# A change to a kernel

A Trainium2 kernel in Tile. Each change is traced through the code before it is run; then its result is given, and at the end why.

## The inputs

From the reference program:

~~~python
D_MODEL = 1024
BATCH = 1
SEQ = 1024
DEPTH = 1
DEC_BATCH = 8
DEC_SEQ = 8
PAST_LEN = 8192
PAGE_SIZE = 128
N_META = 16
CONV_W = 4
CHUNK = 64
LRU_W = 256
LRU_BLOCKS = 4
LRU_BD = LRU_W // LRU_BLOCKS
LRU_C = 8.0
ML_H = 4
ML_D = 96
ML_W = ML_H * ML_D
GLA_H = 4
GLA_DK = 48
GLA_DV = 96
GLA_KW = GLA_H * GLA_DK
GLA_VW = GLA_H * GLA_DV
GLA_RANK = 16
GLA_TAU = 16.0
MIX_W = LRU_W + ML_W + GLA_VW
IN_SIZES = (LRU_W, LRU_W, ML_W, ML_W, GLA_KW, GLA_KW, GLA_VW, GLA_VW, GLA_RANK)
D_IN = 2 * LRU_W + 2 * ML_W + 2 * GLA_KW + 2 * GLA_VW + GLA_RANK
D_FF = 2816
EPS = 1e-6
kernel_name = 'hymba_style_rglru_mlstm_gla_macaron_step'
_first_inputs = setup_inputs
_narrow_inputs = setup_inputs
~~~

The reference program's inputs, by name, type and shape:

~~~text
x_prompt: float32 [1, 1024, 1024]
x_sample: float32 [8, 8, 1024]
state_lru_h: float32 [1, 8, 256]
state_lru_conv: float32 [1, 8, 3, 256]
state_mlstm_C: float32 [1, 8, 4, 96, 96]
state_mlstm_n: float32 [1, 8, 4, 96]
state_mlstm_m: float32 [1, 8, 4]
state_mlstm_conv: float32 [1, 8, 3, 384]
state_gla_S: float32 [1, 8, 4, 48, 96]
meta_tokens: float32 [16, 1024]
ffn1_norm_g: float32 [1, 1024]
ffn1_w1: float32 [1, 1024, 2816]
ffn1_w3: float32 [1, 1024, 2816]
ffn1_w2: float32 [1, 2816, 1024]
mix_norm_g: float32 [1, 1024]
w_in: float32 [1, 1024, 2448]
lru_conv_w: float32 [1, 4, 256]
lru_conv_b: float32 [1, 256]
lru_wa: float32 [1, 4, 64, 64]
lru_ba: float32 [1, 256]
lru_wx: float32 [1, 4, 64, 64]
lru_bx: float32 [1, 256]
lru_lambda: float32 [1, 256]
ml_conv_w: float32 [1, 4, 384]
ml_conv_b: float32 [1, 384]
ml_wq: float32 [1, 4, 96, 96]
ml_wk: float32 [1, 4, 96, 96]
ml_wv: float32 [1, 4, 96, 96]
ml_w_if: float32 [1, 1152, 8]
ml_b_if: float32 [1, 8]
ml_norm_g: float32 [1, 384]
ml_skip: float32 [1, 384]
gla_w_up: float32 [1, 16, 192]
gla_b_up: float32 [1, 192]
gla_norm_g: float32 [1, 384]
w_out: float32 [1, 1024, 1024]
ffn2_norm_g: float32 [1, 1024]
ffn2_w1: float32 [1, 1024, 2816]
ffn2_w3: float32 [1, 1024, 2816]
ffn2_w2: float32 [1, 2816, 1024]
final_norm_g: float32 [1024]
~~~

## The kernel

This version passes the check below. Parts that the changes do not touch are left out, as marked.

~~~python
from contextlib import ExitStack
import concourse.bass as bass
import concourse.tile as tile
from concourse import mybir
from concourse._compat import with_exitstack
F32 = mybir.dt.float32
F32R = mybir.dt.float32r
BF16 = mybir.dt.bfloat16
I32 = mybir.dt.int32
AF = mybir.ActivationFunctionType
OP = mybir.AluOpType
AX = mybir.AxisListType
PSUM = bass.MemoryType.PSUM
D = 1024
FF = 2816
NFB = FF // 128
T = 1104
EPS = 1e-6
NB = [336, 384, 384]
OFF = [0, 336, 720]
CHUNKS = [[(0, 80), (80, 128), (208, 128)], [(0, 128), (128, 128), (256, 128)], [(0, 128), (128, 128), (256, 128)]]
NSEG = 8
GELU_C = 0.7978845608028654
BOOST = 2500
WO = (5, 7)
FIN0 = 4
@with_exitstack
def tile_step(ctx, tc, A, O):
    nc = tc.nc
    V, S, G, PE = nc.vector, nc.scalar, nc.gpsimd, nc.tensor
    cst = ctx.enter_context(tc.tile_pool(name="cst", bufs=1))
    big = ctx.enter_context(tc.tile_pool(name="big", bufs=1))
    wp = ctx.enter_context(tc.tile_pool(name="wp", bufs=3))
    psum = {}
    def psum_phase(ph, name, na, ny, ns=1):
        psum["a"] = ph.enter_context(tc.tile_pool(name=name + "a", bufs=na, space=PSUM, reuse_waits="tile"))
        if ny:
            psum["y"] = ph.enter_context(tc.tile_pool(name=name + "y", bufs=ny, space=PSUM, reuse_waits="tile"))
            psum["s"] = ph.enter_context(tc.tile_pool(name=name + "s", bufs=ns, space=PSUM, reuse_waits="tile"))
    def pa(name):
        return psum["a"].tile([128, 512], F32, tag="a", name=name)
    def py(name):
        return psum["y"].tile([128, 512], F32, tag="y", name=name)
    def ps(name):
        return psum["s"].tile([128, 512], F32, tag="s", name=name)
    def C(shape, name, dt=F32):
        return cst.tile(shape, dt, tag=name, name=name)
    def sel(out, pattern, op, base, cm, fill=0.0):
        G.affine_select(out, out, pattern=pattern, compare_op=op, fill=fill, base=base, channel_multiplier=cm)
# ... lines 50 to 56 left out
    row = {}
    vec = C([128, 128], "vec")
    g1 = C([128, 8], "g1")
    def vc(nm, k=0, p=128):
        if nm == "ffn1_norm_g":
            return g1[:, k : k + 1]
        c = row[nm] + k
        return vec[0:p, c : c + 1]
    def K(shape, name, dt=F32):
        return cst.tile(shape, dt, tag=name, name=name)
# ... lines 67 to 70 left out
    def slot(i):
        return tuple(big.tile([128, 8, NB[i]], F32R, tag=f"{kind}{i}", name=f"{kind}{i}") for kind in ("sh", "sl"))
    cols, cuts = list(NB), list(CHUNKS)
    def split(hi, lo, x):
        S.copy(hi, x)
        V.tensor_tensor(lo, x, hi.bitcast(F32), OP.subtract)
    def rsq(tp, v, p, n, tag=""):
        y = tp.tile([128, 4], F32, tag="rsy" + tag, name="rsy")[:p, :n]
        a = tp.tile([128, 4], F32, tag="rsa" + tag, name="rsa")[:p, :n]
        V.tensor_scalar(a.bitcast(I32), v.bitcast(I32), 1, None, OP.arith_shift_right)
        V.tensor_scalar(y.bitcast(I32), a.bitcast(I32), -1.0, float(0x5F3759DF), OP.mult, OP.add)
        for _ in range(3):
            V.tensor_tensor(a, y, y, OP.mult)
            V.scalar_tensor_tensor(a, a, -0.5, v, OP.mult, OP.mult)
            V.scalar_tensor_tensor(y, a, 1.5, y, OP.add, OP.mult)
        return y
    def xsplit(X, b, k, gname):
        n = cols[b]
        if k == 0:
            slots[b] = slot(b)
        hi, lo = slots[b]
        S.mul(hi[:, k, :n], X[:, k, :n], vc(gname, k))
        V.scalar_tensor_tensor(
            lo[:, k, :n], X[:, k, :n], vc(gname, k), hi[:, k, :n].bitcast(F32), OP.mult, OP.subtract
        )
    sums = {}
    def square(tp, X, b, k):
        n = cols[b]
        if k == 0:
            sums[b] = tp.tile([128, 384], F32, tag="acc", name="acc", bufs=2)[:, :n]
            S.activation(sums[b], X[:, 0, :n], AF.Square)
        else:
            s = tp.tile([128, 384], F32, tag="sq", name="sq")[:, :n]
            S.activation(s, X[:, k, :n], AF.Square)
            G.tensor_tensor(sums[b], sums[b], s, OP.add)
    def rstd(tp, b, ss=None):
        v = tp.tile([128, 4], F32, tag="rsv", name="rsv")
# ... lines 108 to 119 left out
    def rstd_bc(tp, b, ss=None):
        n = cols[b]
        y = rstd(tp, b, ss)
        q = ps("rbp")
        for j, (o, m) in enumerate(cuts[b]):
            d = tp.tile([128, 128], F32, tag="dg", name="dg")
            V.tensor_scalar(d[:m, :m], ident[:m, :m], y[:m, j : j + 1], None, OP.mult)
            PE.matmul(q[:, o : o + m], ones[:m, :], d[:m, :m], start=True, stop=True)
        rb[b] = big.tile([128, n], F32, tag=f"rb{b}", name=f"rb{b}")
        S.copy(rb[b], q[:, :n])
    rb = {}
    def wload(*parts, shape=[128, 8, 128]):
        raw = wp.tile(shape, F32, tag="raw", name="wraw")
        for c, w, src in parts:
            if src is None:
                G.memset(raw[:, :, c : c + w], 0.0)
            else:
                nc.sync.dma_start(raw[:, :, c : c + w], src)
        hi = wp.tile(shape, F32R, tag="whi", name="whi")
        lo = wp.tile(shape, F32R, tag="wlo", name="wlo")
        split(hi, lo, raw)
        return hi, lo
    def gemm3(p, w, x, ks, wsl, xsl):
        i, tot = 0, 3 * len(ks)
        for ww, xx in ((w[0], x[0]), (w[0], x[1]), (w[1], x[0])):
            for k in ks:
                PE.matmul(p, wsl(ww, k), xsl(xx, k), start=i == 0, stop=i == tot - 1)
                i += 1
    def wunit(w, f):
        return wload((0, 128, w.rearrange("(k p) f -> p k f", p=128)[:, :, f * 128 : f * 128 + 128]))
    def ffn(tp, X, w1, w3, w2, done, first=None, start=None):
        GRP = 2
        for f0 in range(0, NFB, GRP):
            hs = {}
            for f in range(f0, f0 + GRP):
                u1, u3 = first if first and f == 0 else (wunit(w1, f), wunit(w3, f))
                for b in range(3):
# ... lines 157 to 162 left out
                    t1 = tp.tile([128, 384], F32, tag="w0", name="t1")[:, :n]
                    t3 = tp.tile([128, 384], F32, tag="w1", name="t3")[:, :n]
                    h = tp.tile([128, 384], F32, tag="w2", name="h")[:, :n]
# ... lines 166 to 170 left out
                    hh = tp.tile([128, 384], F32R, tag=f"hh{f - f0}{b}", name="hh", bufs=1)
                    hl = tp.tile([128, 384], F32R, tag=f"hl{f - f0}{b}", name="hl", bufs=1)
# ... lines 173 to 197 left out
    def w_out(b, out):
        n, t0 = NB[b], 16 if b == 0 else 0
        for d in range(8):
            u = wload((0, 128, wo[:, :, d * 128 : d * 128 + 128]))
            p = pa("pwo")
            gemm3(p[:, t0:n], u, ys[b], range(8), lambda w, k: w[:, k, :], lambda x, k: x[:, k, t0:n])
            out(b, d, p[:, t0:n])
    PIECES = {
# ... lines 206 to 210 left out
    def kslots(h):
        return sorted({(kb, h - kb) for kb, *_ in PIECES[h]})
    def mix(ph):
        psum_phase(ph, "p2", 2, 0)
        pools = {
            k: ph.enter_context(tc.tile_pool(name="p2" + k, bufs=n, space=PSUM, reuse_waits="tile"))
            for k, n in (("m", 2), ("n", 1), ("g", 1), ("h", 1), ("x", 1))
        }
        def bank(k):
            return lambda name: pools[k].tile([128, 512], F32, tag=k, name=name)
        pm, pn2, pg1, pg2, px = (bank(k) for k in "mnghx")
        me = ph.enter_context(tc.tile_pool(name="me", bufs=1, reuse_waits="tile"))
        mt = ph.enter_context(tc.tile_pool(name="mt", bufs=2, reuse_waits="tile"))
        def U(shape, tag, bufs=None, dt=F32):
            pool = me if tag in ("stg", "um", "gr", "cm", "sm", "vx", "num0", "o0", "qf0", "vt0", "qe0", "klT0", "vx0") else mt
            return pool.tile(shape, dt, tag=tag, name=tag, bufs=bufs)
        def TT(p=128, n=384):
            return U([128, 388], "t", 4)[:p, :n]
        def T4(e=96):
            return U([128, 388], "t", 4)[:, : 4 * e].rearrange("p (h e) -> p h e", h=4)
        def GT(p=128, n=384):
            return U([128, 388], "tg", 3)[:p, :n]
        def G4(e=96):
            return U([128, 388], "tg", 3)[:, : 4 * e].rearrange("p (h e) -> p h e", h=4)
# ... lines 235 to 239 left out
        md = tc.dram_tile([4, T], F32, name="m_minus_b")
        def unit(nm, i, banks=(pa, pa, pa)):
            c0 = {"ur": 0, "gr": 256, "um": 512, "z": 896, "qk": 1280, "v": 1664, "g": 2048}[nm]
            if nm == "qk":
# ... lines 244 to 279 left out
        def pieces(b):
            if b:
                return [(lambda d: d[:, 0:384], lambda e, j: e[:, j : j + 384])]
            return [
                (lambda d: d[:, 0:16], lambda e, j: e[:, j : j + 16]),
                (
                    lambda d: d[:, 16:80].rearrange("p (s r) -> p s r", r=8),
                    lambda e, j: e[:, 19:107].rearrange("p (s r) -> p s r", r=11)[:, :, j : j + 8],
                ),
                (lambda d: d[:, 80:336], lambda e, j: e[:, 107 + j : 363 + j]),
            ]
        def conv(b, dst, e, wn, kstep, k, bn):
            for do, eo in pieces(b):
                S.activation(do(dst), eo(e, 0), AF.Identity, scale=vc(wn, k), bias=vc(bn, k))
                for j in range(1, 4):
                    V.scalar_tensor_tensor(do(dst), eo(e, j), vc(wn, kstep * j + k), do(dst), OP.mult, OP.add)
# ... lines 296 to 362 left out
        def mprep(b):
# ... lines 364 to 408 left out
            for j, (o, m) in enumerate(CHUNKS[b]):
                if m == 80:
                    V.tensor_scalar(rows[32:36, 0:16], bb[:, 0:16], -1.0, None, OP.mult)
                    V.tensor_tensor(
                        rows[32:36, 16:80].rearrange("p (s r) -> p s r", r=8),
                        m0s[:, :, None].to_broadcast([4, 8, 8]),
                        bb[:, 16:80].rearrange("p (s r) -> p s r", r=8),
                        OP.subtract,
                    )
                else:
# ... lines 419 to 427 left out
        def m1(b, j):
            o, m = CHUNKS[b][j]
            to = OFF[b] + o
            rows = rowst[b]
            cm = U([128, 3, 128], "cmc", 2)
            nc.sync.dma_start(cm[:, :, :m], zd["cm"][:, :, to : to + m])
# ... lines 434 to 439 left out
            for kb in range(3):
                PE.matmul(
                    p[:m, kb * 96 : kb * 96 + 192], um[:, kb, :m], wvS[:, kb].rearrange("p s c -> p (s c)"),
                    start=kb == 0, stop=kb == 2, skip_group_check=True,
                )
            S.copy(v1[:m, :, 0:96], p[:m, 0:384].rearrange("p (h c) -> p h c", h=4))
            pT = pm("pT")
            PE.transpose(pT[:m, 0:68], rows[0:68, o : o + m], ident[:68, :68])
            gt, et = U([128, 4], "gt"), U([128, 36], "et0" if m == 80 else "et")
            V.tensor_copy(gt[:m], pT[:m, 0:4])
            S.activation(et[:m], pT[:m, 32:68], AF.Exp)
            w = U([128, 4, 128], "wP", 2)
            a = md[:, to : to + m]
            nc.sync.dma_start(w[:m, :, :m], bass.AP(tensor=a.tensor, offset=a.offset, ap=[[0, m]] + list(a.ap)))
            for h in range(4):
                S.activation(w[:m, h, :m], w[:m, h, :m], AF.Exp, scale=-1.0, bias=gt[:m, h : h + 1])
            sel(w[:m, :, :m], [[0, 4], [1, m]], OP.is_ge, 0, -1)
            if m == 80:
# ... lines 458 to 460 left out
            for t, wt in ((kf, wkS), (q, wqS)):
                p = pm("pq").rearrange("p (h t) -> p h t", h=4)
                for h in range(4):
                    ks = kslots(h)
                    for i, (kb, sl) in enumerate(ks):
                        PE.matmul(
                            p[:96, h, :m], wt[:, kb, sl, 0:96], cm[:, kb, :m], start=i == 0, stop=i == len(ks) - 1
                        )
                S.copy(t[:, :, :m], p[:96, :, :m])
            p = pm("pkT")
            for h in range(4):
                PE.transpose(p[:m, h * 96 : h * 96 + 96], kf[:, h, :m], ident[:96, :96])
            S.copy(kT[:m], p[:m, 0:384].rearrange("p (h c) -> p h c", h=4))
            pS = pm("pS").rearrange("p (h t) -> p h t", h=4)
            for h in range(4):
                PE.matmul(pS[:m, h, :m], kf[:, h, :m], q[:, h, :m], start=True, stop=True)
            wk = U([128, 4], "wk")[:m]
            if m == 80:
                w9 = U([128, 4, 9], "w9", 1)
                V.tensor_tensor(w9[:m], w[:m, :, 15:80:8], segm[:m, None, :].to_broadcast([m, 4, 9]), OP.mult)
                V.tensor_reduce(wk, w9[:m], AX.X, OP.add)
            else:
                V.tensor_copy(wk, w[:, :, 127])
            V.tensor_tensor(kT[:m], kT[:m], wk[:, :, None].to_broadcast([m, 4, 96]), OP.mult)
            P = w
            V.tensor_tensor(P[:m, :, :m], w[:m, :, :m], pS[:m, :, :m], OP.mult)
            return cm, o, m, kT, v1, q, P, et
        def m2(b, j, x):
            cm, o, m, kT, v1, q, P, et = x
            num = (U([128, 388], "num0", 1) if m == 80 else TT(128, 388)).rearrange("p (h e) -> p h e", h=4)
            if m == 80:
# ... lines 492 to 494 left out
                for h in range(4):
                    e = slice(h * 97, h * 97 + 97)
                    PE.matmul(pc1[:96, e], kT[:m, h, :], v0[:m, e], start=True, stop=True)
                S.copy(c1, pc1[:96, 0:388].rearrange("p (h e) -> p h e", h=4))
            else:
                pI = pn2("pI")[:, 0:388].rearrange("p (h e) -> p h e", h=4)
                for h in range(4):
                    PE.matmul(pI[:m, h, :], q[:, h, :m], c1[:, h, :], start=True, stop=True)
                for h in range(4):
                    S.mul(num[:m, h, :], pI[:m, h, :], et[:m, h : h + 1])
                pD = pn2("pD")
                PE.matmul(pD[:96, 0:4], sellast, et[:, 0:4], start=True, stop=True)
                dec = U([96, 4], "dec")
                V.tensor_copy(dec, pD[:96, 0:4])
                pc1 = pn2("pc1")
                for h in range(4):
                    PE.matmul(pc1[:96, h * 97 : h * 97 + 97], kT[:m, h, :], v1[:m, h, :], start=True, stop=True)
                for h in range(4):
                    V.scalar_tensor_tensor(
# ... lines 514 to 516 left out
            for h in range(4):
                PE.matmul(pN[:m, h, :], P[:m, h, :m], v1[:m, h, :], start=True, stop=True)
            if m == 80:
                S.copy(num[:m], pN[:m])
            else:
                V.tensor_tensor(num[:m], num[:m], pN[:m], OP.add)
            return cm, o, m, num, et, q, kT, v1
        def msamp(x):
# ... lines 525 to 527 left out
            V.tensor_tensor(
                dl[:m], et[:m, None, 0:4].to_broadcast([m, 8, 4]), lastm[:m, :, None].to_broadcast([m, 8, 4]), OP.mult
            )
            PE.matmul(pD[:96, 0:32], ones[:m, :96], dl[:m].rearrange("p s h -> p (s h)"), start=True, stop=True)
            dec = U([96, 8, 4], "dec0", 1)
            V.tensor_copy(dec, pD[:96, 0:32].rearrange("p (s h) -> p s h", h=4))
            ns = U([96, 8, 4], "ns", 1)
            for h in range(4):
                cs = U([96, 8, 97], "sm", 2)
                nc.scalar.dma_start(cs[:, :, 0:96], A["state_mlstm_C"][:, h].rearrange("s d e -> d s e"))
                G.tensor_copy(cs[:, :, 96], n0s[:, :, h])
                qa = qxt[:96]
                V.tensor_copy(
                    bass.AP(tensor=qa.tensor, offset=qa.offset + 16, ap=[qa.ap[0], [88, 8], [1, 8]]),
# ... lines 542 to 544 left out
                for s in range(8):
                    PE.matmul(pI[:m, 0:97], qxt[:96, s, :], cs[:, s, :], start=s == 0, stop=s == 7)
                V.scalar_tensor_tensor(num[:m, h, :], pI[:m, 0:97], et[:m, h : h + 1], num[:m, h, :], OP.mult, OP.add)
                V.tensor_tensor(cs, cs, dec[:, :, h : h + 1].to_broadcast([96, 8, 97]), OP.mult)
                for s0 in (0, 4):
                    vx = U([128, 4, 97], "vx", 1)
                    V.tensor_tensor(
                        vx[:m], v1[:m, h : h + 1, :].to_broadcast([m, 4, 97]),
                        segm[:m, s0 + 1 : s0 + 5, None].to_broadcast([m, 4, 97]), OP.mult,
                    )
                    pc1 = px("pc1")[:96, 0:388].rearrange("p (s e) -> p s e", e=97)
                    PE.matmul(pc1, kT[:m, h, :], vx[:m], start=True, stop=True)
                    V.tensor_tensor(cs[:, s0 : s0 + 4, :], cs[:, s0 : s0 + 4, :], pc1, OP.add)
                V.tensor_copy(ns[:, :, h], cs[:, :, 96])
# ... lines 559 to 561 left out
            nt = U([32, 128], "cst")[:, :96]
            S.copy(nt, pn[:32, 0:96])
            nc.scalar.dma_start(O["s_n"], nt)
        def m3(b, j, x):
# ... lines 566 to 592 left out
            if b == 2 and j == 2:
# ... lines 594 to 596 left out
                nt = U([32, 128], "cst")
                S.copy(nt[:4, :96], pn[:4, 0:96])
                nc.scalar.dma_start(O["p_n"], nt[:4, :96])
        def to_f(pool, src, m):
            p = pool("pyT").rearrange("p (k t) -> p k t", k=4)
            s = src.rearrange("p h e -> p (h e)")
            for k in range(3):
                PE.transpose(p[:, k, :m], s[:m, k * 128 : k * 128 + 128], ident[:m, :m])
            return p
        def gprep(b):
            n = NB[b]
            alr = U([128, 384], "gr", 1)
            nc.sync.dma_start(alr[:, :n], zd["qk"][:, 2, OFF[b] : OFF[b] + n])
            for a in range(2):
                p = pg1("plg")
                PE.matmul(p[:, :n], wup[:, a, :], alr[:, :n], start=True, stop=True)
                mn, l, bc = GT(128, n), GT(128, n), TT(128, n)
                V.tensor_scalar(mn, p[:, :n], bup16[:, a : a + 1], 0.0, OP.add, OP.min)
                S.activation(l, p[:, :n], AF.Abs, scale=16.0, bias=vc("gla_b_up", a))
                S.activation(l, l, AF.Exp, scale=-1.0)
                S.activation(l, l, AF.Ln, bias=1.0)
                V.scalar_tensor_tensor(mn, l, -1.0 / 16.0, mn, OP.mult, OP.add)
                for o, m in CHUNKS[b]:
                    d0 = rm0 if m == 80 else ones
                    V.tensor_tensor_scan(bc[:, o : o + m], d0, mn[:, o : o + m], 0.0, OP.mult, OP.add)
                nc.sync.dma_start(zd["bc"][:, a, OFF[b] : OFF[b] + n], bc)
        def g1(b, j):
            o, m = CHUNKS[b][j]
            to = OFF[b] + o
            half = m // 2
            qk = U([128, 4, 128], "qk", 2)
            nc.sync.dma_start(qk[:, :, :m], zd["qk"][:, :, to : to + m])
            q, k = qk[:, 0:2, :m], qk[:, 2:4, :m]
            vf = U([128, 3, 128], "vf", 1)
            nc.sync.dma_start(vf[:, :, :m], zd["v"][:, :, to : to + m])
            p = pg1("pv")
            for kb in range(3):
                PE.transpose(p[:m, kb * 128 : kb * 128 + 128], vf[:, kb, :m], ident)
            v = U([128, 384], "vt0", 1) if m == 80 else U([128, 384], "vt", 2)
            S.copy(v[:m], p[:m, 0:384])
            qb, at = qbd[(3 * b + j) % 2], ats[(3 * b + j) % 2]
            S.copy(qb[0:64, :, 0, :m], qk[0:64, 0:2, :m])
            S.copy(qb[64:128, :, 1, :m], qk[64:128, 0:2, :m])
            bcc = U([128, 2, 128], "bcc", 2)[:, :, :m]
            nc.sync.dma_start(bcc, zd["bc"][:, :, to : to + m])
            def H2():
                return U([128, 2, 128], "h", 6)
            def pA():
                return pg1("pA").rearrange("p (a h t) -> p a h t", a=2, h=2)
            def level(hs, lim):
                nb = lim // (2 * hs)
                d = H2()
                dv = d[:, :, :lim].rearrange("p a (n r) -> p a n r", r=2 * hs)
                bv = bcc[:, :, :lim].rearrange("p a (n r) -> p a n r", r=2 * hs)
                V.tensor_tensor(dv, bv, bv[:, :, :, hs : hs + 1].to_broadcast([128, 2, nb, 2 * hs]), OP.subtract)
                S.activation(dv[:, :, :, hs:], dv[:, :, :, hs:], AF.Exp)
                S.activation(dv[:, :, :, :hs], dv[:, :, :, :hs], AF.Exp, scale=-1.0)
                kE = H2()
                V.tensor_tensor(kE[:, :, :lim], k[:, :, :lim], d[:, :, :lim], OP.mult)
                qE = H2().rearrange("p a (h t) -> p a h t", h=2)
                for a in range(2):
                    V.tensor_tensor(
                        qE[:, a, :, : nb * hs].rearrange("p h (n r) -> p h n r", r=hs),
                        qb[:, a, :, :lim].rearrange("p h (n r) -> p h n r", r=2 * hs)[:, :, :, hs:],
                        dv[:, a, None, :, hs:].to_broadcast([128, 2, nb, hs]),
                        OP.mult,
                    )
                return kE, qE
            def put(dst, p):
                S.copy(dst.rearrange("p (a h) t -> p a h t", a=2), p)
            def pred(p, hs):
                msk = lev[hs][:m, None, :half].bitcast(I32).to_broadcast([m, 4, half]).rearrange("p h (n r) -> p h n r", r=hs)
                src = p.rearrange("p a h t -> p (a h) t")[:m, :, :half].rearrange("p h (n r) -> p h n r", r=hs)
                V.copy_predicated(at[:m, :, :m].rearrange("p h (n r) -> p h n r", r=2 * hs)[:, :, :, hs:], msk, src)
            if m == 128:
                nb64 = U([128, 2], "nb64")
                V.tensor_scalar(nb64, bcc[:, :, 64], -1.0, None, OP.mult)
                d, kE, qE = H2(), H2(), H2().rearrange("p a (h t) -> p a h t", h=2)
                for a in range(2):
                    S.activation(d[:, a, 0:65], bcc[:, a, 0:65], AF.Exp, scale=-1.0, bias=bcc[:, a, 64:65])
                    V.tensor_tensor(kE[:, a, 0:65], k[:, a, 0:65], d[:, a, 0:65], OP.mult)
                d = H2()
                for a in range(2):
                    S.activation(d[:, a, 64:128], bcc[:, a, 64:128], AF.Exp, bias=nb64[:, a : a + 1])
                    V.tensor_tensor(
                        qE[:, a], qb[:, a, :, 64:128], d[:, a, None, 64:128].to_broadcast([128, 2, 64]), OP.mult
                    )
                p = pA()
                for a in range(2):
                    PE.matmul(p[0:65, a, :, 0:64], kE[:, a, 0:65], qE[:, a], start=True, stop=True)
                put(at[0:65, :, 64:128], p[0:65, :, :, 0:64])
                kE, qE = level(32, 128)
                p = pA()
                for i in range(2):
                    for a in range(2):
                        PE.matmul(
                            p[64 * i : 64 * i + 33, a, :, 0:32], kE[:, a, 64 * i : 64 * i + 33],
                            qE[:, a, :, 32 * i : 32 * i + 32], start=True, stop=True,
                        )
                for i in range(2):
                    r0, r1 = 64 * i, 64 * i + 33
                    put(at[r0:r1, :, r1 - 1 : r1 + 31], p[r0:r1, :, :, 0:32])
                p = pA()
                for a in range(2):
                    PE.matmul(p[0:32, a, :, 0:1], k[:, a, 0:32], qb[:, a, :, 0:1], start=True, stop=True)
                put(at[0:1, :, 0:1], p[0:1, :, :, 0:1])
                lv = (16, 8, 4, 2)
            else:
                kE, qE = level(8, 16)
                p = pA()
                for a in range(2):
                    PE.matmul(p[0:9, a, :, 0:8], kE[:, a, 0:9], qE[:, a, :, 0:8], start=True, stop=True)
                put(at[0:9, :, 8:16], p[0:9, :, :, 0:8])
                p = pA()
                for a in range(2):
                    PE.matmul(p[:m, a, :, 0:10], k[:, a, :], qb[:, a, :, 0:80:8], start=True, stop=True)
                V.copy_predicated(
                    at[:m, :, 0:80:8], lev0[:m, None, :].bitcast(I32).to_broadcast([m, 4, 10]),
                    p.rearrange("p a h t -> p (a h) t")[:m, :, 0:10],
                )
                lv = (4, 2)
            for hs in lv:
                kE, qE = level(hs, m)
                p = pA()
                for a in range(2):
                    PE.matmul(p[:m, a, :, :half], kE[:, a, :m], qE[:, a, :, :half], start=True, stop=True)
                pred(p, hs)
            k2, d = H2(), H2()
            V.tensor_tensor(d[:, :, :half], bcc[:, :, 1::2], bcc[:, :, 0::2], OP.subtract)
            S.activation(d[:, :, :half], d[:, :, :half], AF.Exp)
            V.tensor_tensor(k2[:, :, 0:m:2], k[:, :, 0::2], d[:, :, :half], OP.mult)
            G.tensor_copy(k2[:, :, 1:m:2], k[:, :, 1::2])
            p = pA()
            for a in range(2):
                PE.matmul(p[:m, a, :, :half], k2[:, a, :m], qb[:, a, :, 1:m:2], start=True, stop=True)
            pred(p, 1)
            kl = H2()
            qe = U([128, 2, 80], "qe0", 1) if m == 80 else U([128, 2, 128], "qe", 1)
            klT = U([128, 2, 128], "klT0", 1) if m == 80 else U([128, 2, 128], "klT", 2)
            S.activation(qe[:, :, :m], bcc, AF.Exp)
            V.tensor_tensor(qe[:, :, :m], qe[:, :, :m], q, OP.mult)
            if m == 128:
                for a in range(2):
                    S.activation(kl[:, a, :], bcc[:, a, :], AF.Exp, scale=-1.0, bias=bcc[:, a, 127:128])
            else:
                for a in range(2):
                    V.tensor_scalar(kl[:, a, 0:16], bcc[:, a, 0:16], -1.0, bcc[:, a, 15:16], OP.mult, OP.add)
                    V.tensor_tensor(
                        kl[:, a, 16:80].rearrange("p (s r) -> p s r", r=8),
                        bcc[:, a, 23:80:8, None].to_broadcast([128, 8, 8]),
                        bcc[:, a, 16:80].rearrange("p (s r) -> p s r", r=8),
                        OP.subtract,
                    )
                S.activation(kl[:, :, :80], kl[:, :, :80], AF.Exp)
            V.tensor_tensor(kl[:, :, :m], kl[:, :, :m], k, OP.mult)
            p = pg1("pkl").rearrange("p (a t) -> p a t", a=4)
            for a in range(2):
                PE.transpose(p[:m, a, :], kl[:, a, :m], ident)
            S.copy(klT[:m], p[:m, 0:2, :])
            return to, m, bcc, at, v, qe, klT
        def g2(b, j, x):
            to, m, bcc, at, v, qe, klT = x
            o_ = U([128, 388], "o0", 1)[:, 0:384].rearrange("p (h e) -> p h e", h=4) if m == 80 else G4()
            if m == 128:
                el = U([128, 2], "el")
                S.activation(el, bcc[:, :, 127], AF.Exp)
                pO = pg2("pO")[:, 0:384].rearrange("p (h e) -> p h e", h=4)
                for a in range(2):
                    PE.matmul(pO[:, 2 * a : 2 * a + 2, :], qe[:, a, :], s1[:, a], start=True, stop=False)
                    for i in range(2):
                        h = 2 * a + i
                        PE.matmul(pO[:, h, :], at[:, h, :], v[:, h * 96 : h * 96 + 96], start=False, stop=i == 1)
                S.copy(o_, pO)
                pS = pg2("pSg")[:, 0:384].rearrange("p (a e) -> p a e", a=2)
                for a in range(2):
                    PE.matmul(pS[:, a, :], klT[:, a, :], v[:, a * 192 : a * 192 + 192], start=True, stop=True)
                for a in range(2):
                    for i in range(2):
                        r = slice(64 * i, 64 * i + 64)
                        V.scalar_tensor_tensor(
                            s1[r, a, i, :], s1[r, a, i, :], el[r, a : a + 1], pS[r, a, i * 96 : i * 96 + 96], OP.mult, OP.add
                        )
            else:
                pO = pg2("pO")[:, 0:384].rearrange("p (h e) -> p h e", h=4)
                for h in range(4):
                    PE.matmul(pO[:m, h, :], at[:m, h, :m], v[:m, h * 96 : h * 96 + 96], start=True, stop=True)
                S.copy(o_[:m], pO[:m])
                v0 = U([128, 4, 97], "vx", 1).rearrange("p s e -> p (s e)")
                S.mul(v0[:m, 0:384], v[:m], segm[:m, 0:1])
                pS = pg2("pSg")[:, 0:384].rearrange("p (a e) -> p a e", a=2)
                for a in range(2):
                    PE.matmul(pS[:, a, :], klT[:m, a, :], v0[:m, a * 192 : a * 192 + 192], start=True, stop=True)
                for i in range(2):
                    r = slice(64 * i, 64 * i + 64)
                    S.copy(s1[r, :, i, :], pS[r, :, i * 96 : i * 96 + 96])
                S.activation(el8, bcc[:, :, 23:80:8], AF.Exp)
            return to, m, o_, qe, klT, v
        def gsamp(x):
            to, m, o_, qe, klT, v = x
            for a in range(2):
# ... lines 797 to 802 left out
                V.tensor_copy(
                    bass.AP(tensor=qxt.tensor, offset=qxt.offset + 16, ap=[qxt.ap[0], [88, 8], [1, 8]]),
                    qe[:, a, 16:80].rearrange("p (s r) -> p s r", r=8),
                )
                for i in range(2):
                    h = 2 * a + i
                    r = slice(64 * i, 64 * i + 64)
                    po = px("pO")[:m, 0:96]
                    for s in range(8):
                        PE.matmul(po, qxt[r, s, :], ssm[r, s, :], start=s == 0, stop=s == 7)
                    V.tensor_tensor(o_[:m, h, :], o_[:m, h, :], po, OP.add)
                V.tensor_tensor(ssm, ssm, el8[:, a, :, None].to_broadcast([128, 8, 96]), OP.mult)
                for s0 in (0, 4):
                    pc1 = px("pc1")[:, 0:384].rearrange("p (s e) -> p s e", e=96)
                    for i in range(2):
                        h = 2 * a + i
                        r = slice(64 * i, 64 * i + 64)
                        vx = U([128, 4, 97], "vx", 1)[:, :, 0:96]
                        V.tensor_tensor(
                            vx[:m], v[:m, None, h * 96 : h * 96 + 96].to_broadcast([m, 4, 96]),
                            segm[:m, s0 + 1 : s0 + 5, None].to_broadcast([m, 4, 96]), OP.mult,
                        )
                        PE.matmul(pc1[r], klT[:m, a, r], vx[:m], start=True, stop=True)
                    V.tensor_tensor(ssm[:, s0 : s0 + 4, :], ssm[:, s0 : s0 + 4, :], pc1, OP.add)
                for i in range(2):
                    nc.sync.dma_start(O["s_S"][:, 2 * a + i].rearrange("s k v -> k s v"), ssm[64 * i : 64 * i + 48])
        def g3(b, j, x):
# ... lines 830 to 846 left out
            if b == 2 and j == 2:
                for a in range(2):
                    for i in range(2):
                        nc.sync.dma_start(O["p_S"][2 * a + i], s1[64 * i : 64 * i + 48, a, i, :])
        first = [[(pa, pa, pm)], [(pm, pa, pa)]]
        for nm in ("ur", "gr", "um", "qk", "v", "g", "z"):
            for i in range(zd[nm].shape[1]):
                unit(nm, i, *first.pop(0) if first else ())
        def out01(b, d, p):
            n, t0 = NB[b], 16 if b == 0 else 0
            x = U([128, 384], "stg", 2)[:, t0:n]
            nc.sync.dma_start(x, xdr[b][:, d, t0:n])
            V.tensor_tensor(x, x, p, OP.add)
            nc.sync.dma_start(xdr2[b][:, d, t0:n], x)
        def ylru(b):
            n = NB[b]
            for k in range(2):
                t = GT(128, n)
                nc.sync.dma_start(t, yd[:, k, OFF[b] : OFF[b] + n])
                split(ys[b][0][:, k, :n], ys[b][1][:, k, :n], t)
        el8 = U([128, 2, 8], "el8", 1)
        def fin(x):
            m3(*x[0])
            g3(*x[1])
# ... lines 871 to 898 left out
    with ExitStack() as ph:
        xp = ph.enter_context(tc.tile_pool(name="x1", bufs=1))
        tp = ph.enter_context(tc.tile_pool(name="t1", bufs=2))
        psum_phase(ph, "p1", 4, 3)
        X = [xp.tile([128, 8, NB[b]], F32, tag=f"x{b}", name=f"x{b}") for b in range(3)]
        park = [big.tile([128, 8, 384], F32R, tag=tag, name=tag) for tag in ("sl1", "sh2", "sl2")]
        xt = {}
        for b in range(3):
            if b == 1:
                first = [wunit(A[w], 0) for w in ("ffn1_w1", "ffn1_w3")]
            for j, (o, m) in enumerate(CHUNKS[b]):
                t = park[b].rearrange("p k t -> p (k t)").bitcast(F32)[:, 1024 * j : 1024 * j + 1024]
                if b == 0 and j == 0:
# ... lines 912 to 917 left out
        def start(b):
            ss = tp.tile([128, 4], F32, tag="ss", name="ss")
            if b == 0:
                V.memset(ss, 1.0)
            for j, (o, m) in enumerate(CHUNKS[b]):
                for q in range(2):
                    p = (py if b else pa)("xps").rearrange("p (k t) -> p k t", k=4)
# ... lines 925 to 928 left out
                    if q == 0:
                        S.copy(X[b][:, 4 * q : 4 * q + 4, o : o + m], p[:, :, :m])
                    else:
                        V.tensor_copy(X[b][:, 4 * q : 4 * q + 4, o : o + m], p[:, :, :m])
# ... lines 933 to 936 left out
            for k in range(8):
                xsplit(X[b], b, k, "ffn1_norm_g")
            for j, (o, m) in enumerate(CHUNKS[b]):
                S.activation(xt[b, j][:m], xt[b, j][:m], AF.Square, accum_out=ss[:m, j : j + 1])
            rstd_bc(tp, b, ss)
        def done(b, k):
            xsplit(X[b], b, k, "mix_norm_g")
            square(tp, X[b], b, k)
            if k == 7:
                nc.sync.dma_start(xdr[b][:, :, : NB[b]], X[b])
                rstd_bc(tp, b)
# ... lines 948 to 950 left out
        def tmp(shape, tag="su"):
            return tp.tile(shape, F32, tag=tag, name=tag, bufs=1)
        vs = C([128, 128], "vstage")
        G.memset(vs, 0.0)
        r0 = 0
        for nm, k in (
            ("mix_norm_g", 8), ("ffn2_norm_g", 8), ("final_norm_g", 8),
            ("lru_conv_w", 8), ("lru_conv_b", 2), ("lru_ba", 2), ("lru_bx", 2), ("lru_lambda", 2),
            ("ml_conv_w", 12), ("ml_conv_b", 3), ("ml_skip", 3), ("ml_norm_g", 3), ("gla_norm_g", 3),
        ):
            nc.sync.dma_start(vs[r0 : r0 + k, :], A[nm].rearrange("(k p) -> k p", p=128))
            row[nm] = r0
            r0 += k
        row["gla_b_up"] = r0
        nc.sync.dma_start(
            vs[r0 : r0 + 2, :].rearrange("a (h c) -> a h c", h=2)[:, :, 0:48],
            A["gla_b_up"].rearrange("(a h c) -> a h c", a=2, h=2),
        )
# ... lines 969 to 971 left out
        lev = {}
        for hs in (16, 8, 4, 2, 1):
            nb = 64 // hs
            t = K([128, 64], f"lev{hs}")
            G.memset(t, 1.0)
            tv = t.rearrange("p (n r) -> p n r", r=hs)
            sel(tv, [[-2 * hs, nb], [0, hs]], OP.is_ge, 0, 1)
            sel(tv, [[2 * hs, nb], [0, hs]], OP.is_ge, hs, -1)
            lev[hs] = t
        lev0 = K([128, 10], "lev0")
        G.memset(lev0, 1.0)
        sel(lev0, [[-8, 10]], OP.is_equal, 0, 1)
        sellast = K([128, 96], "sellast")
        G.memset(sellast, 1.0)
        sel(sellast, [[0, 96]], OP.is_equal, -127, 1)
        segm = K([128, 9], "segm")
        G.memset(segm, 1.0)
        sel(segm[:, 0:1], [[0, 1]], OP.is_ge, 15, -1)
        sel(segm[:, 1:9], [[-8, 8]], OP.is_ge, -16, 1)
        sel(segm[:, 1:9], [[8, 8]], OP.is_ge, 23, -1)
        lastm = K([128, 8], "lastm")
        G.memset(lastm, 1.0)
        sel(lastm, [[-8, 8]], OP.is_equal, -23, 1)
        rm0 = K([128, 80], "rm0")
        G.memset(rm0, 1.0)
        G.memset(rm0[:, 0:80:8], 0.0)
        G.memset(rm0[:, 8:9], 1.0)
        ats = [K([128, 4, 128], f"at{i}") for i in range(2)]
        qbd = [K([128, 2, 2, 128], f"qbd{i}") for i in range(2)]
        rowst = [K([68, 384], f"rows{i}") for i in range(3)]
        c1 = K([96, 4, 97], "c1")
        s1 = K([128, 2, 2, 96], "s1")
        qxt = K([128, 8, 80], "qx")
        mcar = K([4, 1], "mcar")
        hcar = K([128, 2], "hcar")
        for t in [s1, qxt] + qbd + ats + rowst:
            G.memset(t, 0.0)
        wkS = K([128, 3, 2, 96], "wkS")
        wvS = K([128, 3, 2, 96], "wvS")
        wqS = K([128, 3, 2, 96], "wqS")
        wg = K([128, 3, 2, 36], "wg")
        for t in (wkS, wvS, wqS, wg):
            G.memset(t, 0.0)
        for t, nm in ((wkS, "ml_wk"), (wvS, "ml_wv"), (wqS, "ml_wq")):
            for h in range(4):
                for kb, r0, r1, d0 in PIECES[h]:
                    nc.sync.dma_start(t[r0:r1, kb, h - kb, :], A[nm][h, d0 : d0 + r1 - r0, :])
        wif = tmp([96, 12, 8], "wif")
        nc.sync.dma_start(wif, A["ml_w_if"].rearrange("(j p) c -> p j c", p=96))
        wT = []
        for nm in ("ml_wq", "ml_wk", "ml_wv"):
            t = tmp([96, 4, 96], "wt" + nm)
            nc.sync.dma_start(t, A[nm].rearrange("h d e -> d h e"))
            p = ps("pwT")
            for h in range(4):
                PE.transpose(p[:96, h * 96 : h * 96 + 96], t[:, h, :], ident[:96, :96])
            tt = tmp([96, 4, 96], "wt" + nm)
            S.copy(tt, p[:96, :384].rearrange("p (h e) -> p h e", h=4))
            wT.append(tt)
        pg = ps("pg")
        G.tensor_scalar(wkS, wkS, 0.5, None, OP.mult)
        G.tensor_scalar(wqS, wqS, 0.5 * 96**-0.5, None, OP.mult)
        for h in range(4):
            for kb, r0, r1, d0 in PIECES[h]:
                c = kb * 16 + (h - kb) * 8
                d1 = d0 + r1 - r0
                PE.matmul(pg[r0:r1, c : c + 8], wT[0][:, h, d0:d1], wif[:, h, :], start=True, stop=False)
                PE.matmul(pg[r0:r1, c : c + 8], wT[1][:, h, d0:d1], wif[:, 4 + h, :], start=False, stop=True)
                PE.matmul(pg[r0:r1, 48 + c : 56 + c], wT[2][:, h, d0:d1], wif[:, 8 + h, :], start=True, stop=True)
                for i, f in ((0, 0.5), (1, 1.0)):
                    for g in range(2):
                        gc = 48 * i + c + 4 * g
                        V.tensor_scalar(wg[r0:r1, kb, i, 32 * g : 32 * g + 4], pg[r0:r1, gc : gc + 4], f, None, OP.mult)
        wa = K([128, 2, 128], "wa")
        wx = K([128, 2, 128], "wx")
# ... lines 1047 to 1064 left out
        S.activation(ax, vec[:, r_ : r_ + 2], AF.Abs)
        S.activation(ex, ax, AF.Exp, scale=-1.0)
        S.activation(ex, ex, AF.Ln, bias=1.0)
        V.tensor_scalar(ax, vec[:, r_ : r_ + 2], -1.0, 0.0, OP.mult, OP.max)
        V.tensor_tensor(sp, ax, ex, OP.add)
# ... lines 1070 to 1072 left out
        def scaled(c, k, nm, f):
            V.tensor_scalar(pc[:, c : c + k], vec[:, row[nm] : row[nm] + k], f, None, OP.mult)
            return pc[:, c : c + k]
# ... lines 1076 to 1103 left out
        for _ in run:
# ... lines 1105 to 1107 left out
    with ExitStack() as ph:
        cols[0], cuts[0] = NB[0] - 16, [(0, 64), (64, 128), (192, 128)]
        skip = (16, 0, 0)
        xp = ph.enter_context(tc.tile_pool(name="x3", bufs=1, reuse_waits="tile"))
        tp = ph.enter_context(tc.tile_pool(name="t3", bufs=2, reuse_waits="tile"))
        psum_phase(ph, "p3", 4, 3)
        X = [xp.tile([128, 8, cols[b]], F32, tag=f"x{b}", name=f"x{b}") for b in range(3)]
# ... lines 1115 to 1121 left out
        def out2(b, d, p):
            V.tensor_tensor(X[2][:, d, :], X[2][:, d, :], p, OP.add)
# ... lines 1124 to 1128 left out
        def done(b, k):
# ... lines 1130 to 1135 left out
            for j, (o, m) in enumerate(cuts[b]):
                yt = wp.tile([128, 1024], F32, tag="raw", name="yt")
# ... lines 1138 to 1151 left out
        for _ in ffn(tp, X, A["ffn2_w1"], A["ffn2_w3"], A["ffn2_w2"], done):
            pass
_INS = [
# ... lines 1155 to 1160 left out
_FLAT = {
# ... lines 1162 to 1172 left out
_OUTS = [
# ... lines 1174 to 1181 left out
def kernel(**inputs):
# ... lines 1183 to 1189 left out
    for name in _INS:
        a = _np.ascontiguousarray(inputs[name]).reshape(_FLAT[name])
        arrays[f"in_{name}_dram"] = a
        ins[name] = nc.dram_tensor(f"in_{name}_dram", a.shape, _mybir.dt.from_np(a.dtype), kind="ExternalInput").ap()
    for name, shape, _ in _OUTS:
        outs[name] = nc.dram_tensor(f"out_{name}_dram", shape, F32, kind="ExternalOutput").ap()
    with _tile.TileContext(nc, schedule_with_timeline_sim=True) as tc:
        tile_step(tc, ins, outs)
    r = _run(nc, [arrays], core_ids=[0])
    return tuple(r.results[0][f"out_{name}_dram"].reshape(full) for name, _, full in _OUTS)
~~~

## The check

Each version is built for the chip and then run in the instruction-level simulator with its race detector on. The run must end, and the outputs must be finite and agree with the reference within bounds. A version can fail by a data race, a semaphore race, a deadlock, NaN or inf, wrong values, a read of memory that it has not written, or a refusal by the build. The simulator fills memory that was never written with NaN and refuses most reads of bytes that still belong to an earlier tile. Tile gives a tile its slot at its first write; tiles of one tag take their slots in the order in which the code first writes them, while other ready work may be reordered; a deadlock over slots is found when the kernel is built.

## Change 1, to the kernel above

~~~diff
--- before.py
+++ after.py
@@ -634,33 +634,31 @@
                 PE.transpose(p[:m, kb * 128 : kb * 128 + 128], vf[:, kb, :m], ident)
             v = U([128, 384], "vt0", 1) if m == 80 else U([128, 384], "vt", 2)
             S.copy(v[:m], p[:m, 0:384])
-            qb, at = qbd[(3 * b + j) % 2], ats[(3 * b + j) % 2]
-            S.copy(qb[0:64, :, 0, :m], qk[0:64, 0:2, :m])
-            S.copy(qb[64:128, :, 1, :m], qk[64:128, 0:2, :m])
+            at = ats[(3 * b + j) % 2]
             bcc = U([128, 2, 128], "bcc", 2)[:, :, :m]
             nc.sync.dma_start(bcc, zd["bc"][:, :, to : to + m])
             def H2():
                 return U([128, 2, 128], "h", 6)
-            def pA():
-                return pg1("pA").rearrange("p (a h t) -> p a h t", a=2, h=2)
-            def level(hs, lim):
+            def HQ():
+                return U([128, 2, 64], "hq", 3)
+            def heads(p, x, y):
+                for a in range(2):
+                    for i in range(2):
+                        r = slice(64 * i, 64 * i + 64)
+                        PE.matmul(p[:, a, i, :], x[r, a], y[r, a], start=True, stop=True)
+            def scaled_kq(hs, lim):
                 nb = lim // (2 * hs)
-                d = H2()
+                d, kE, qE = H2(), H2(), HQ()
                 dv = d[:, :, :lim].rearrange("p a (n r) -> p a n r", r=2 * hs)
                 bv = bcc[:, :, :lim].rearrange("p a (n r) -> p a n r", r=2 * hs)
                 V.tensor_tensor(dv, bv, bv[:, :, :, hs : hs + 1].to_broadcast([128, 2, nb, 2 * hs]), OP.subtract)
                 S.activation(dv[:, :, :, hs:], dv[:, :, :, hs:], AF.Exp)
                 S.activation(dv[:, :, :, :hs], dv[:, :, :, :hs], AF.Exp, scale=-1.0)
-                kE = H2()
                 V.tensor_tensor(kE[:, :, :lim], k[:, :, :lim], d[:, :, :lim], OP.mult)
-                qE = H2().rearrange("p a (h t) -> p a h t", h=2)
-                for a in range(2):
-                    V.tensor_tensor(
-                        qE[:, a, :, : nb * hs].rearrange("p h (n r) -> p h n r", r=hs),
-                        qb[:, a, :, :lim].rearrange("p h (n r) -> p h n r", r=2 * hs)[:, :, :, hs:],
-                        dv[:, a, None, :, hs:].to_broadcast([128, 2, nb, hs]),
-                        OP.mult,
-                    )
+                V.tensor_tensor(
+                    qE[:, :, : nb * hs].rearrange("p a (n r) -> p a n r", r=hs),
+                    q[:, :, :lim].rearrange("p a (n r) -> p a n r", r=2 * hs)[:, :, :, hs:], dv[:, :, :, hs:], OP.mult,
+                )
                 return kE, qE
             def put(dst, p):
                 S.copy(dst.rearrange("p (a h) t -> p a h t", a=2), p)
@@ -668,68 +666,72 @@
                 msk = lev[hs][:m, None, :half].bitcast(I32).to_broadcast([m, 4, half]).rearrange("p h (n r) -> p h n r", r=hs)
                 src = p.rearrange("p a h t -> p (a h) t")[:m, :, :half].rearrange("p h (n r) -> p h n r", r=hs)
                 V.copy_predicated(at[:m, :, :m].rearrange("p h (n r) -> p h n r", r=2 * hs)[:, :, :, hs:], msk, src)
-            if m == 128:
+            def level(hs):
+                kE, qE = scaled_kq(hs, m)
+                return (
+                    lambda p: heads(p[:m, :, :, :half], kE[:, :, :m], qE[:, :, :half]),
+                    lambda p: pred(p, hs),
+                )
+            def level64():
                 nb64 = U([128, 2], "nb64")
                 V.tensor_scalar(nb64, bcc[:, :, 64], -1.0, None, OP.mult)
-                d, kE, qE = H2(), H2(), H2().rearrange("p a (h t) -> p a h t", h=2)
+                d, kE, qE = H2(), H2(), HQ()
                 for a in range(2):
                     S.activation(d[:, a, 0:65], bcc[:, a, 0:65], AF.Exp, scale=-1.0, bias=bcc[:, a, 64:65])
-                    V.tensor_tensor(kE[:, a, 0:65], k[:, a, 0:65], d[:, a, 0:65], OP.mult)
-                d = H2()
+                V.tensor_tensor(kE[:, :, 0:65], k[:, :, 0:65], d[:, :, 0:65], OP.mult)
                 for a in range(2):
-                    S.activation(d[:, a, 64:128], bcc[:, a, 64:128], AF.Exp, bias=nb64[:, a : a + 1])
-                    V.tensor_tensor(
-                        qE[:, a], qb[:, a, :, 64:128], d[:, a, None, 64:128].to_broadcast([128, 2, 64]), OP.mult
-                    )
-                p = pA()
-                for a in range(2):
-                    PE.matmul(p[0:65, a, :, 0:64], kE[:, a, 0:65], qE[:, a], start=True, stop=True)
-                put(at[0:65, :, 64:128], p[0:65, :, :, 0:64])
-                kE, qE = level(32, 128)
-                p = pA()
-                for i in range(2):
-                    for a in range(2):
-                        PE.matmul(
-                            p[64 * i : 64 * i + 33, a, :, 0:32], kE[:, a, 64 * i : 64 * i + 33],
-                            qE[:, a, :, 32 * i : 32 * i + 32], start=True, stop=True,
-                        )
-                for i in range(2):
-                    r0, r1 = 64 * i, 64 * i + 33
-                    put(at[r0:r1, :, r1 - 1 : r1 + 31], p[r0:r1, :, :, 0:32])
-                p = pA()
-                for a in range(2):
-                    PE.matmul(p[0:32, a, :, 0:1], k[:, a, 0:32], qb[:, a, :, 0:1], start=True, stop=True)
-                put(at[0:1, :, 0:1], p[0:1, :, :, 0:1])
-                lv = (16, 8, 4, 2)
+                    S.activation(qE[:, a], bcc[:, a, 64:128], AF.Exp, bias=nb64[:, a : a + 1])
+                V.tensor_tensor(qE, qE, q[:, :, 64:128], OP.mult)
+                return (
+                    lambda p: heads(p[0:65], kE[:, :, 0:65], qE),
+                    lambda p: put(at[0:65, :, 64:128], p[0:65]),
+                )
+            def level32():
+                kE, qE = scaled_kq(32, 128)
+                def products(p):
+                    for i in range(2):
+                        r0 = 64 * i
+                        heads(p[r0 : r0 + 33, :, :, 0:32], kE[:, :, r0 : r0 + 33], qE[:, :, 32 * i : 32 * i + 32])
+                    heads(p[0:32, :, :, 32:33], k[:, :, 0:32], q[:, :, 0:1])
+                def place(p):
+                    for i in range(2):
+                        r0, r1 = 64 * i, 64 * i + 33
+                        put(at[r0:r1, :, r1 - 1 : r1 + 31], p[r0:r1, :, :, 0:32])
+                    put(at[0:1, :, 0:1], p[0:1, :, :, 32:33])
+                return products, place
+            def level8():
+                kE, qE = scaled_kq(8, 16)
+                return (
+                    lambda p: heads(p[0:9, :, :, 0:8], kE[:, :, 0:9], qE[:, :, 0:8]),
+                    lambda p: put(at[0:9, :, 8:16], p[0:9, :, :, 0:8]),
+                )
+            def firsts():
+                msk = lev0[:m, None, :].bitcast(I32).to_broadcast([m, 4, 10])
+                return (
+                    lambda p: heads(p[:m, :, :, 0:10], k, q[:, :, 0:80:8]),
+                    lambda p: V.copy_predicated(at[:m, :, 0:80:8], msk, p.rearrange("p a h t -> p (a h) t")[:m, :, 0:10]),
+                )
+            def level1():
+                k2, d = H2(), HQ()
+                V.tensor_tensor(d[:, :, :half], bcc[:, :, 1::2], bcc[:, :, 0::2], OP.subtract)
+                S.activation(d[:, :, :half], d[:, :, :half], AF.Exp)
+                V.tensor_tensor(k2[:, :, 0:m:2], k[:, :, 0::2], d[:, :, :half], OP.mult)
+                G.tensor_copy(k2[:, :, 1:m:2], k[:, :, 1::2])
+                return (
+                    lambda p: heads(p[:m, :, :, :half], k2[:, :, :m], q[:, :, 1:m:2]),
+                    lambda p: pred(p, 1),
+                )
+            if m == 128:
+                banks = [[level64, level32], [lambda: level(16), lambda: level(8)], [lambda: level(4), lambda: level(2)], [level1]]
             else:
-                kE, qE = level(8, 16)
-                p = pA()
-                for a in range(2):
-                    PE.matmul(p[0:9, a, :, 0:8], kE[:, a, 0:9], qE[:, a, :, 0:8], start=True, stop=True)
-                put(at[0:9, :, 8:16], p[0:9, :, :, 0:8])
-                p = pA()
-                for a in range(2):
-                    PE.matmul(p[:m, a, :, 0:10], k[:, a, :], qb[:, a, :, 0:80:8], start=True, stop=True)
-                V.copy_predicated(
-                    at[:m, :, 0:80:8], lev0[:m, None, :].bitcast(I32).to_broadcast([m, 4, 10]),
-                    p.rearrange("p a h t -> p (a h) t")[:m, :, 0:10],
-                )
-                lv = (4, 2)
-            for hs in lv:
-                kE, qE = level(hs, m)
-                p = pA()
-                for a in range(2):
-                    PE.matmul(p[:m, a, :, :half], kE[:, a, :m], qE[:, a, :, :half], start=True, stop=True)
-                pred(p, hs)
-            k2, d = H2(), H2()
-            V.tensor_tensor(d[:, :, :half], bcc[:, :, 1::2], bcc[:, :, 0::2], OP.subtract)
-            S.activation(d[:, :, :half], d[:, :, :half], AF.Exp)
-            V.tensor_tensor(k2[:, :, 0:m:2], k[:, :, 0::2], d[:, :, :half], OP.mult)
-            G.tensor_copy(k2[:, :, 1:m:2], k[:, :, 1::2])
-            p = pA()
-            for a in range(2):
-                PE.matmul(p[:m, a, :, :half], k2[:, a, :m], qb[:, a, :, 1:m:2], start=True, stop=True)
-            pred(p, 1)
+                banks = [[level8, firsts], [lambda: level(4), lambda: level(2)], [level1]]
+            for fs in banks:
+                us = [f() for f in fs]
+                p = pg1("pA").rearrange("p (j a h t) -> p j a h t", j=2, a=2, h=2)
+                for i, (products, _) in enumerate(us):
+                    products(p[:, i])
+                for i, (_, place) in enumerate(us):
+                    place(p[:, i])
             kl = H2()
             qe = U([128, 2, 80], "qe0", 1) if m == 80 else U([128, 2, 128], "qe", 1)
             klT = U([128, 2, 128], "klT0", 1) if m == 80 else U([128, 2, 128], "klT", 2)
@@ -997,14 +999,13 @@
         G.memset(rm0[:, 0:80:8], 0.0)
         G.memset(rm0[:, 8:9], 1.0)
         ats = [K([128, 4, 128], f"at{i}") for i in range(2)]
-        qbd = [K([128, 2, 2, 128], f"qbd{i}") for i in range(2)]
         rowst = [K([68, 384], f"rows{i}") for i in range(3)]
         c1 = K([96, 4, 97], "c1")
         s1 = K([128, 2, 2, 96], "s1")
         qxt = K([128, 8, 80], "qx")
         mcar = K([4, 1], "mcar")
         hcar = K([128, 2], "hcar")
-        for t in [s1, qxt] + qbd + ats + rowst:
+        for t in [s1, qxt] + ats + rowst:
             G.memset(t, 0.0)
         wkS = K([128, 3, 2, 96], "wkS")
         wvS = K([128, 3, 2, 96], "wvS")
~~~

### Trace

1. The hunks, in order.
- Hunk 1, `g1`: drops `qb` and its two `S.copy`; drops `pA`; adds `HQ` (tag "hq", `[128, 2, 64]`, 3 bufs, pool `mt`) and `heads`, four matmuls over `r = slice(64 * i, 64 * i + 64)`; `level` becomes `scaled_kq`, with `qE` from `q`.
- Hunk 2, `g1`: the levels become closures `level`, `level64`, `level32`, `level8`, `firsts`, `level1`; two levels share one `pg1("pA")` tile viewed as `j=2, a=2, h=2`; tags "h", "hq", "nb64", "g"; writes `at`.
- Hunk 3, setup: `qbd` and its memsets go.

2. Shapes. The bank has 512 fp32 columns, so `t = 512 / 8 = 64`, and column = 256j + 128a + 64i + t. `half` is 64 for m = 128 and 40 for m = 80; both fit. In `level64`, `p[0:65]` is `[65, 2, 2, 64]`; `x[r, a]` is `[64, 65]`, `y[r, a]` is `[64, 64]`, the output `[65, 64]`. In `firsts`, `k[r, a]` is `[64, 80]`, `q[:, :, 0:80:8]` gives 10 columns, the output `[80, 10]`. Contraction, output partitions and columns agree in each.

3. Values. Old: `qb[0:64, :, 0]` held the low partitions, `qb[64:128, :, 1]` the high ones, zeros elsewhere, so a 128-row contraction gave head 0 from rows 0:64 and head 1 from rows 64:128. New: `x[r, a]` against `y[r, a]` sums the same 64 rows into `p[:, a, i, :]`. `qE = q * dv[..., hs:]` is the old product without the zero halves. In `level64`, `qE = exp(bcc[64:128] - bcc[64]) * q[64:128]`, as before. The arithmetic is unchanged.

4. Written bits. Does a second level in the bank spoil the first? Every matmul in `heads` has `start=True, stop=True`. The Trainium skill, "PSUM — Partial Sum Buffer", states that a first matmul clears bits over the bank, not data, and that several complete groups may be packed in a bank when nothing accumulates. Columns are disjoint: `level32` uses t 0:32 and 32:33 of j = 1, `level64` all of j = 0. Data survives.

5. Unwritten reads. `put(at[0:65, ...], p[0:65])` reads what `heads(p[0:65], ...)` wrote. `place` reads rows 0:33 and 64:97, t 0:32, both written, and `p[0:1, :, :, 32:33]`, written by `heads(p[0:32, :, :, 32:33], ...)`. `pred` reads `[:m, :, :half]`, fully written; `(a h)` merges since strides are 128 and 64. In `level8`, lim = 16, nb = 1: `kE[:, :, :16]` and `qE[:, :, :8]` are written, 0:9 and 0:8 read. For m = 80, hs = 4: nb = 10, nb·hs = 40 = `half`. `level64` writes `d[:, a, 0:65]` for both a before the single multiply. `qbd` has no other printed reader; its only use was in `g1`. The code driving `g1` (lines 871 to 898) is left out.

6. Slots of "h", 6 bufs. For m = 128, pair one writes d, kE, d, kE: four tiles. Each `d` is released after its V multiplies, each `kE` after its matmuls, which need the single "g" slot, last held by `pv` and freed by `S.copy(v[:m], ...)`. Pair two takes slots five and six, then reuses released `d` slots or waits for the matmuls of pair one, which depend on nothing in pair two. The last group takes `k2`, then `kl`. No cycle forms.

7. Slots of "hq", 3 bufs. At most two are held per pair. The fourth `qE` needs the first released by `level64`'s matmuls, earlier in the code on PE. In `level1`, `d` is an "hq" tile written `[:, :, :half]` and released after the `k2` multiply. The "g" bank of a pair is freed by `place`, which reads only that pair's output. Every wait points backwards.

8. Space. Added: "hq", 2·64·4 = 512 bytes × 3 = 1536 bytes per partition. Removed: `qbd`, 2·2·128·4 = 2048 bytes × 2 = 4096. SBUF shrinks, and PSUM keeps the same pools.

9. Operand legality. Both operands of each matmul start at partition 0 or both at 64. The Trainium skill, "TensorE: Matmul & The Clock Gate", allows tile positions 0/32/64/96, with the row taken from the operands' start and the column from the output's start. Outputs start at 0 or, in `level32`, 64. The new V multiplies have both SBUF inputs starting at partition 0, and `put` and `pred` read one PSUM input. Nothing here breaks a stated operand rule.

10. Neighbours on TensorE inside `heads`. First call, `level64`, j = 0:
- a=0, i=0: rows 0:64, output partitions 0:65, columns 0:64.
- a=0, i=1: rows 64:128, output partitions 0:65, columns 64:128.
- a=1, i=0: rows 0:64, columns 128:192.
- a=1, i=1: rows 64:128, columns 192:256.
For m = 80 the first call is `level8`: the same alternation onto partitions 0:9, 8 columns each. Consecutive matmuls thus come from different row tiles, (0) and (64), and write one bank and the same quadrants. The old code contracted over all 128 rows, one row tile throughout.

11. Is that pair ordered? The PSUM page cited in step 4 states that different row tiles cannot access one bank at once, that software must synchronise them, and that two such writes into one bank and quadrant were measured to raise the collision error at four or more fp32 columns. Matmuls start and end in program order, yet those in distinct row groups overlap, starting a few nanoseconds apart. Tile gives two TensorE instructions queue order only. What else could separate them? The byte ranges are disjoint, and an edge between two TensorE instructions gives queue order only. The inputs are the same tiles `kE` and `qE`, complete before the i=0 matmul, so the i=1 matmul gets no further wait. No other engine touches the bank in between, because all `products` run before any `place`.

12. A comparable place in the passing code: `gsamp` writes `po` from `qxt[r, s, :]` with r changing. There each i takes a new `px("pO")` tile from a one-slot pool, and `V.tensor_tensor(o_..., po, OP.add)` must read the first before the second is written, which orders the row tiles. Its `pc1[r]` matmuls share rows `:m` and differ in column tile. `heads` has neither protection.

13. Weighing. Values, written bits, unwritten reads, slots and space all close. The fault left is the pair i=0, i=1 in `heads`: two row tiles writing one "pA" bank and quadrant with nothing between them, present in every call of `g1`, on every schedule. A refusal at build time is conceivable, but no printed line or stated operand rule shows one. The forecast is a PSUM bank conflict reported at the first `heads` call.

Verdict before the run: it fails with a data race (chance of passing: 17 in 100).

### Result

The version failed with a data race.

~~~text
PsumBankConflict: PSUM bank conflict (core 0): PE WRITE(pA_10080) and the earlier PE WRITE(pA_10080) both use PSUM bank 5, partitions 0-31, and nothing orders them: the earlier instruction is PE instruction #6085 and engine PE is only synchronized with PE instructions through #6068. PSUM collision: two Tensor Engine matmuls from different row tiles (stationary operands at SBUF partitions 0 and 64, tiling mode 64x32) write the same PSUM bank quadrant (partitions 0-8 and 0-8) without ordering. The PE array runs different row tiles of one tiling mode concurrently; on trn2 this is NRT error 1004 (PSUM_COLLISION) at 4 or more fp32 columns per matmul and silently wrong sums at 1-2 columns.
Prior Instruction I-10081 :  PE Matmult wait:S[Activation_49]>=517 out=[dt.float32@pA_10080_set:[[512, 9], [1, 8]]] in=[dt.float32@hq_10074_set:[[128, 64], [1, 8]], dt.float32@h_10073_set:[[256, 64], [1, 9]]] start_tensor_calc=True stop_tensor_calc=True tile_size=(64, 32) tile_position=(0, 0) 
Current Instruction I-10082 :  PE Matmult out=[dt.float32@pA_10080_set+64:[[512, 9], [1, 8]]] in=[dt.float32@hq_10074_set+8192:[[128, 64], [1, 8]], dt.float32@h_10073_set+16384:[[256, 64], [1, 9]]] start_tensor_calc=True stop_tensor_calc=True tile_size=(64, 32) tile_position=(64, 0) 
~~~

## Trying a fix

Steps 10 and 11 found this fault. I-10081 and I-10082 are the i = 0 and i = 1 matmuls of `heads` in `level8`: stationary operands at partitions 0 and 64, outputs on partitions 0-8 of one `pA` tile, columns 0 and 64 onwards, unordered.

~~~diff
--- before.py
+++ after.py
@@ -644,7 +644,6 @@
             def heads(p, x, y):
                 for a in range(2):
-                    for i in range(2):
-                        r = slice(64 * i, 64 * i + 64)
-                        PE.matmul(p[:, a, i, :], x[r, a], y[r, a], start=True, stop=True)
+                    r = slice(64 * hd, 64 * hd + 64)
+                    PE.matmul(p[:, a, hd, :], x[r, a], y[r, a], start=True, stop=True)
             def scaled_kq(hs, lim):
                 nb = lim // (2 * hs)
@@ -662,9 +661,9 @@
                 return kE, qE
             def put(dst, p):
-                S.copy(dst.rearrange("p (a h) t -> p a h t", a=2), p)
+                S.copy(dst.rearrange("p (a h) t -> p a h t", a=2)[:, :, hd], p[:, :, hd])
             def pred(p, hs):
-                msk = lev[hs][:m, None, :half].bitcast(I32).to_broadcast([m, 4, half]).rearrange("p h (n r) -> p h n r", r=hs)
-                src = p.rearrange("p a h t -> p (a h) t")[:m, :, :half].rearrange("p h (n r) -> p h n r", r=hs)
-                V.copy_predicated(at[:m, :, :m].rearrange("p h (n r) -> p h n r", r=2 * hs)[:, :, :, hs:], msk, src)
+                msk = lev[hs][:m, None, :half].bitcast(I32).to_broadcast([m, 2, half]).rearrange("p h (n r) -> p h n r", r=hs)
+                src = p[:m, :, hd, :half].rearrange("p h (n r) -> p h n r", r=hs)
+                V.copy_predicated(at[:m, hd::2, :m].rearrange("p h (n r) -> p h n r", r=2 * hs)[:, :, :, hs:], msk, src)
             def level(hs):
                 kE, qE = scaled_kq(hs, m)
@@ -707,8 +706,8 @@
                 )
             def firsts():
-                msk = lev0[:m, None, :].bitcast(I32).to_broadcast([m, 4, 10])
+                msk = lev0[:m, None, :].bitcast(I32).to_broadcast([m, 2, 10])
                 return (
                     lambda p: heads(p[:m, :, :, 0:10], k, q[:, :, 0:80:8]),
-                    lambda p: V.copy_predicated(at[:m, :, 0:80:8], msk, p.rearrange("p a h t -> p (a h) t")[:m, :, 0:10]),
+                    lambda p: V.copy_predicated(at[:m, hd::2, 0:80:8], msk, p[:m, :, hd, 0:10]),
                 )
             def level1():
@@ -728,9 +727,10 @@
             for fs in banks:
                 us = [f() for f in fs]
-                p = pg1("pA").rearrange("p (j a h t) -> p j a h t", j=2, a=2, h=2)
-                for i, (products, _) in enumerate(us):
-                    products(p[:, i])
-                for i, (_, place) in enumerate(us):
-                    place(p[:, i])
+                for hd in range(2):
+                    p = pg1("pA").rearrange("p (j a h t) -> p j a h t", j=2, a=2, h=2)
+                    for i, (products, _) in enumerate(us):
+                        products(p[:, i])
+                    for i, (_, place) in enumerate(us):
+                        place(p[:, i])
             kl = H2()
             qe = U([128, 2, 80], "qe0", 1) if m == 80 else U([128, 2, 128], "qe", 1)
~~~

Each `pA` tile now takes matmuls of one row tile. The pool behind `pg1` has one slot, so the second tile's first write waits for the `place` reads of the first, which wait for its matmuls. Two levels still share a tile, and no buffer is added. The longer hold on `kE` and `qE` points only backwards. The remaining risks are the stepped `hd::2` slices of `at` and a second fault hidden behind this one; both look small. Chance of passing: 87 in 100.

The patched version passed the check.

The pass confirms that one `pA` tile per row tile, taken from the one-slot pool, orders the two heads; the patched version was not run on a chip. The patch cures the fault and keeps `qbd` gone. It gives up overlap between the heads and part of the bank sharing: 8 `pA` tiles per m = 128 call, as many as before the change, against 4 in the change. Taking one head's tile from `pg2` would likely keep that overlap; no run tested it.

## Why change 1 failed

The Trainium skill, "PSUM — Partial Sum Buffer", gives the rule: matmuls from different row tiles of one tiling mode may not write one bank and quadrant unordered, even on disjoint columns. Before the change the zeros in `qbd` separated the heads, and each matmul contracted all 128 rows, one row tile.

A chip would be harmed (not run): the 8-column pair gives error 1004, and the one-column product in `level32` risks silently wrong sums.

The trace in hindsight. Steps 10 and 11 decided it, by the real cause. Step 10 tabulated `level64` first; the reported pair is its second case, `level8`. Step 12 named the protection in `gsamp`, a new one-slot tile per head, which the patched version uses.

The refusal left open in step 13 did not come. The patched version still contracts 64 rows per head and lets two levels share a bank, so its pass bears out the values of step 3 and the packing of step 4. It also built without a deadlock over slots, though it holds `kE` and `qE` longer than steps 6 and 7 assumed.

To carry over. When a change splits a 128-row matmul into matmuls of different row tiles, such as partitions 0:64 and 64:128, list the PSUM bank and quadrant each one writes. Two matmuls from different row tiles of one tiling mode in one bank and quadrant can collide even on disjoint columns, unless the later one waits until the earlier one has finished.
